# A change to a kernel

A Trainium2 kernel in raw Bass. Each change is traced through the code before it is run; then its result is given, and at the end why.

## The inputs

From the reference program:

~~~python
D_MODEL = 1024
BATCH = 1
SEQ = 128
DEPTH = 4
DEC_BATCH = 1
DEC_SEQ = 256
PAST_LEN = 128
GRID_W = 64
N_MIXERS = 4
Q_BLOCK = 128
RMS_EPS = 1e-6
ROPE_THETA = 10000.0
NEG_INF = -1e30
D_FF = 2816
FFN_RES = 0.5
N_MOD = 9
HEAD_DIM = 64
A_HEADS = 16
A_KV_HEADS = 4
A_WINDOW = 128
B_HEADS = 16
B_KV_HEADS = 4
C_HEADS = 16
C_Q_RANK = 384
C_KV_RANK = 256
C_NOPE = 64
C_ROPE = 32
C_V = 64
C_QK = C_NOPE + C_ROPE
D_HEADS = 16
NA_ROWS = 8
NA_COLS = 16
NA_QCOLS = 16
NA_KCOLS = 2 * NA_COLS
N_A = (DEPTH + 3) // 4
N_B = (DEPTH + 2) // 4
N_C = (DEPTH + 1) // 4
N_D = DEPTH // 4
kernel_name = 'hybrid_diffusion_interleaved_step'
~~~

The reference program's inputs, by name, type and shape:

~~~text
x_prompt: float32 [1, 128, 1024]
x_sample: float32 [1, 256, 1024]
cache_a_k: float32 [1, 1, 128, 4, 64]
cache_a_v: float32 [1, 1, 128, 4, 64]
cache_b_k: float32 [1, 1, 128, 4, 64]
cache_b_v: float32 [1, 1, 128, 4, 64]
cache_c_kv: float32 [1, 1, 128, 256]
cache_c_krope: float32 [1, 1, 128, 32]
cache_d_k: float32 [1, 1, 128, 16, 64]
cache_d_v: float32 [1, 1, 128, 16, 64]
c: float32 [1, 1024]
c_ctx: float32 [1024]
mod_w: float32 [4, 1024, 9216]
mod_b: float32 [4, 9216]
norm_ff1: float32 [4, 1024]
norm_mix: float32 [4, 1024]
norm_ff2: float32 [4, 1024]
ff1_w_gu: float32 [4, 1024, 5632]
ff1_w_down: float32 [4, 2816, 1024]
ff2_w_gu: float32 [4, 1024, 5632]
ff2_w_down: float32 [4, 2816, 1024]
a_w_qkv: float32 [1, 1024, 1536]
a_q_norm: float32 [1, 64]
a_k_norm: float32 [1, 64]
a_sink: float32 [1, 16]
a_w_o: float32 [1, 1024, 1024]
b_w_qkv: float32 [1, 1024, 1536]
b_q_norm: float32 [1, 64]
b_k_norm: float32 [1, 64]
b_w_o: float32 [1, 1024, 1024]
c_w_down: float32 [1, 1024, 672]
c_q_lnorm: float32 [1, 384]
c_kv_lnorm: float32 [1, 256]
c_w_uq: float32 [1, 384, 1536]
c_w_ukv: float32 [1, 256, 2048]
c_q_norm: float32 [1, 96]
c_k_norm: float32 [1, 96]
c_w_o: float32 [1, 1024, 1024]
d_w_qkv: float32 [1, 1024, 3072]
d_q_norm: float32 [1, 64]
d_k_norm: float32 [1, 64]
d_rpb: float32 [1, 16, 15, 31]
d_w_o: float32 [1, 1024, 1024]
~~~

## The kernel

This version passes the check below. Parts that the changes do not touch are left out, as marked.

~~~python
from contextlib import ExitStack
import numpy as np
import concourse.bass as bass
from concourse import mybir
ALU = mybir.AluOpType
ACT = mybir.ActivationFunctionType
AX = mybir.AxisListType
F32 = mybir.dt.float32
F32R = mybir.dt.float32r
P = 128
D = 1024
KD = D // P
N_CTX = 128
N_LAT = 256
N_TOK = N_CTX + N_LAT
TT = N_TOK // P
N_PAST = 128
# ... lines 18 to 21 left out
HD = 64
# ... lines 23 to 27 left out
C_Q_RANK, C_KV_RANK, C_ROPE, C_NOPE = 384, 256, 32, 64
KQ, KC = C_Q_RANK // P, C_KV_RANK // P
C_QK = C_NOPE + C_ROPE
# ... lines 31 to 35 left out
RMS_EPS = 1e-6
# ... lines 37 to 40 left out
GU_CHUNK = KD * 2 * P
DN_STEPS = KD
DN_CHUNK = KF * P
WO_STEPS = KD // 2
# ... lines 45 to 51 stand in the diff
C_UQ_W, C_UKV_W = 2 * C_QK, 2 * 2 * HD
C_UP_CHUNK = KQ * C_UQ_W + KC * C_UKV_W
SLOT = QKV_CHUNK
N_PART = 9
SLABS = ((0, 1), (2, 3, 4), (5, 6, 7), ())
SLAB_SLOTS = 4
# ... lines 58 to 64 stand in the diff
HPG = {"A": 4, "B": 4, "C": 2, "D": 2}
KVPG = {"A": 1, "B": 1, "C": 2, "D": 2}
def stage_kind(s):
    return "ABCD"[(s // 3) % 4] if s % 3 == 1 else "F"
def chunk_base():
    per = {"F": GU_STEPS + DN_STEPS, "A": 4 + WO_STEPS, "B": 4 + WO_STEPS,
           "C": 2 + 8 + WO_STEPS, "D": 8 + WO_STEPS}
    base = [0]
    for s in range(N_STAGE):
        assert base[-1] % 2 == 0
        base.append(base[-1] + per[stage_kind(s)])
    return base
CB = chunk_base()
def first_part(s):
# ... lines 79 to 84 stand in the diff
    def __init__(self, sem, start=0):
        self.sem, self.n, self.at = sem, start, {}
    def mark(self, key, times=1):
        self.at[key] = self.n
        self.n += times
    def after(self, key, i=0):
        return self.at[key] + i + 1
class Chain:
    def __init__(self, eng, s):
        self.eng, self.sem, self.base, self.per, self.i, self.local = eng, s, 0, 0, None, 0
# ... lines 95 to 97 left out
    def link(self, ins):
        ins.then_inc(self.sem, 1)
# ... lines 100 to 106 left out
def qkt_types(kind):
    if kind in "AB":
        return [("q", 0, P), ("q", 1, P), ("k", 0, P)]
    if kind == "D":
        return [("q", 0, P), ("k", 0, P)]
    return [("q", 0, C_QK), ("q", 1, C_QK), ("k", 0, C_QK), ("k", 1, C_QK)]
def build(nc, a, out):
    with ExitStack() as ctx:
        def sb(name, shape, dt=F32):
            return ctx.enter_context(nc.sbuf_tensor(name, shape, dt))[:]
        def sem(name):
            return ctx.enter_context(nc.semaphore(name))
        ps = ctx.enter_context(nc.psum_tensor("ps", [P, 8, 512], F32))[:]
        x = sb("x", [P, KD, N_TOK])
        h_hi = sb("h_hi", [P, KD, N_TOK], F32R)
        h_lo = sb("h_lo", [P, KD, N_TOK], F32R)
        w_raw = [sb(f"w_raw{i}", [P, SLOT]) for i in range(2)]
        w_hi, scaled = [], []
        for i in range(2):
            with ExitStack() as tail:
                tail.enter_context(nc.sbuf_tensor(f"w_hi{i}_chunk", [P, GU_CHUNK], F32R))
                scaled.append(tail.enter_context(nc.sbuf_tensor(f"scaled{i}", [P, D], F32))[:])
            w_hi.append(sb(f"w_hi{i}", [P, SLOT], F32R))
        w_lo = [sb(f"w_lo{i}", [P, SLOT], F32R) for i in range(2)]
# ... lines 131 to 151 left out
        w_split_hi = Count(sem("w_split_hi"))
        w_split_lo = Count(sem("w_split_lo"), 2)
        w_used = Count(sem("w_used"), 2)
        slab_scaled = sem("slab_scaled")
        slab_added = sem("slab_added")
        slab_summed = sem("slab_summed")
        part_turned = sem("part_turned")
        part_read = sem("part_read")
        act_ready = Count(sem("act_ready"), 2)
        x_updated = Count(sem("x_updated"), 2)
        sq_ready = Count(sem("sq_ready"))
        ssq_ready = Count(sem("ssq_ready"), 1)
        silu_ready = Count(sem("silu_ready"))
        act_hi_ready = Count(sem("act_hi_ready"))
        prod_ready = Count(sem("prod_ready"), 2)
        stats_made = Count(sem("stats_made"))
        ms_ready = Count(sem("ms_ready"))
        rstd_ready = Count(sem("rstd_ready"))
        diag_ready = Count(sem("diag_ready"))
        rbc_made = Count(sem("rbc_made"))
# ... lines 172 to 177 stand in the diff
        hrs_ready = Count(sem("hrs_ready"))
        qn_ready = Count(sem("qn_ready"))
        qkt_made = Count(sem("qkt_made"))
        qkt_ready = Count(sem("qkt_ready"))
        s_made = Count(sem("s_made"))
        max_ready = Count(sem("max_ready"))
        exp_ready = Count(sem("exp_ready"))
        pt_made = Count(sem("pt_made"))
        pt_ready = Count(sem("pt_ready"))
        o_made = Count(sem("o_made"))
        o_ready = Count(sem("o_ready"))
        ot_made = Count(sem("ot_made"))
        ot_hi_ready = Count(sem("ot_hi_ready"))
        ot_ready = Count(sem("ot_ready"))
        wo_half = Count(sem("wo_half"))
        c_raw_ready = sem("c_raw_ready")
        c_rstd_ready = Count(sem("c_rstd_ready"))
        kr_ready = Count(sem("kr_ready"))
        c_norm_ready = Count(sem("c_norm_ready"))
# ... lines 197 to 203 left out
        first_unit, kv_sent, n_kv = {}, {}, 0
        sq_ready.mark(-1, KD)
        ssq_ready.mark(-1, KD)
        for s in range(N_STAGE):
# ... lines 208 to 211 left out
            w_used.mark(s, n_chunks)
            if kind == "F":
                for c in (act_ready, silu_ready, act_hi_ready, prod_ready):
                    c.mark(s, GU_STEPS)
            else:
                first_unit[s] = s_made.n
                if kind == "C":
                    for key in ("ms", "kr", "cq"):
                        c_norm_ready.mark(key)
                    c_rstd_ready.mark("ms")
# ... lines 222 to 228 stand in the diff
                    qn_ready.mark((s, g))
                    types = len(qkt_types(kind))
                    qkt_made.mark((s, g), types)
                    qkt_ready.mark((s, g), types)
                    for u in range(len(units(kind))):
                        for c in (s_made, max_ready, exp_ready, pt_made, pt_ready, o_made, o_ready):
                            c.mark((s, g, u))
                    ot_made.mark((s, g))
                    ot_hi_ready.mark((s, g))
                    ot_ready.mark((s, g))
# ... lines 239 to 250 left out
        for kind in "FABCD":
# ... lines 252 to 329 left out
        for kind in "ABCD":
# ... lines 331 to 334 left out
        n_down = {"A": 0, "B": 0, "C": 2, "D": 0}
# ... lines 336 to 352 left out
        def added_to(part, k):
            return (KD - 1) * (part - 1) + k
# ... lines 355 to 477 left out
                            ins = pool.tensor_copy(v["cat"][:, :, h, C_NOPE:C_QK], v["kr"][:])
# ... lines 479 to 491 left out
        def _(pe):
# ... lines 493 to 503 left out
            def norm(s):
# ... lines 505 to 508 left out
                mm.then_inc(stats_made.sem, 1)
# ... lines 510 to 512 left out
            def gu_first(s):
                pe.wait_ge(w_split_lo.sem, w_split_lo.after(s, 0))
                w = [q[0][:, 0:GU_CHUNK].rearrange("p (k u c) -> p k u c", k=KD, u=2) for q in (w_hi, w_lo)]
                for k in range(KD):
                    pe.wait_ge(h_ready.sem, h_ready.after(s, k))
                    for u in range(2):
                        for i, (lh, rh) in enumerate(((w[0], h_hi), (w[0], h_lo), (w[1], h_hi))):
                            mm = pe.matmul(ps[:, u, 0:N_TOK], lh[:, k, u, :], rh[:, k, :],
                                           start=(k == 0 and i == 0), stop=(k == KD - 1 and i == 2))
                mm.then_inc(w_used.sem, 1)
            def gu_step(s, j, par):
                pe.wait_ge(w_split_hi.sem, w_split_hi.after(s, j))
# ... lines 525 to 531 left out
                pe.wait_ge(w_split_lo.sem, w_split_lo.after(s, j))
                for u in range(2):
                    for k in range(KD):
                        mm = pe.matmul(ps[:, 2 * par + u, 0:N_TOK], w[1][:, k, u, :], h_hi[:, k, :],
                                       start=False, stop=(k == KD - 1))
                mm.then_inc(w_used.sem, 1)
            def dn_step(s, m, par, first=False):
                c = GU_STEPS + m
                pe.wait_ge(w_split_hi.sem, w_split_hi.after(s, c))
# ... lines 541 to 544 left out
                for k in range(KF):
                    if first and k >= KF - 2:
                        pe.wait_ge(act_ready.sem, act_ready.after(s, k))
                    for y in (act_hi, act_lo):
                        pe.matmul(ps[:, par, 0:N_TOK], w_hi[par][:, k * P:(k + 1) * P],
                                  y[:, k * N_TOK:(k + 1) * N_TOK], start=(k == 0 and y is act_hi), stop=False)
                pe.wait_ge(w_split_lo.sem, w_split_lo.after(s, c))
                for k in range(KF):
                    mm = pe.matmul(ps[:, par, 0:N_TOK], w_lo[par][:, k * P:(k + 1) * P],
                                   act_hi[:, k * N_TOK:(k + 1) * N_TOK], start=False, stop=(k == KF - 1))
                mm.then_inc(w_used.sem, 1)
            def split_product(bank, cols, left, right, n, rows=P):
                for k in range(n):
                    for i, (lh, rh) in enumerate(((0, 0), (0, 1), (1, 0))):
# ... lines 559 to 611 stand in the diff
                        col = n + (2 if what == "k" else 0)
                        for t in range(4 if what == "k" else TT):
                            mm = pe.transpose(ps[0:w, bank, t * P:(t + 1) * P], v["cat"][:, t, col, :], ident[:])
                    else:
                        at = n * P if what == "q" else HPG[kind] * HD
                        for t in range(TT):
                            mm = pe.transpose(ps[:, bank, t * P:(t + 1) * P], v["qn"][:, t, at:at + P], ident[:])
                    mm.then_inc(qkt_made.sem, 1)
            def scores(s, g, u, uu):
# ... lines 621 to 633 stand in the diff
                for h in heads:
                    if kind == "C":
                        q = v["qt"][0:C_QK, h, t * P:(t + 1) * P]
# ... lines 637 to 641 left out
                    if what == "ctx":
                        mm = pe.matmul(ps[:, bank, h * P:(h + 1) * P], q, k[:, 0:P], start=True, stop=True)
                        if kind != "C" and h == HPG[kind] - 2:
                            chain.link(mm)
                    elif kind == "C":
                        mm = pe.matmul(ps[:, bank, 0:N_LAT + N_PAST], q, k[:, P:P + N_LAT + N_PAST],
                                       start=True, stop=True)
                    else:
                        cache = v["ck"][half, g, :]
                        pe.matmul(ps[:, bank, 0:N_LAT], q, k[:, P:P + N_LAT], start=True, stop=True)
                        mm = pe.matmul(ps[:, bank, N_LAT:N_LAT + N_PAST], q, cache, start=True, stop=True)
                mm.then_inc(s_made.sem, 1)
            def turn_p(s, g, u, uu):
# ... lines 655 to 661 stand in the diff
                                      tiles[kind]["p"][uu % 3][:, n * P:(n + 1) * P], ident[:])
                mm.then_inc(pt_made.sem, 1)
            def values(s, g, u, uu):
                kind = stage_kind(s)
                v = tiles[kind]
                what, h, t = units(kind)[u]
                pt, bank = v["pt"][uu % 2], B_O[uu % 2]
                pe.wait_ge(pt_ready.sem, pt_ready.after((s, g, u)))
                if u >= 2:
                    pe.wait_ge(o_ready.sem, o_ready.at[(s, g, u)] - 1)
                elif g >= 1:
                    pe.wait_ge(ot_ready.sem, ot_ready.after((s, g - 1)))
                def val(t, h):
# ... lines 675 to 681 left out
                    return v["raw"][g % 2][:, t, at:at + HD]
                if what == "ctx":
                    for h in range(HPG[kind]):
                        mm = pe.matmul(ps[:, bank, h * HD:(h + 1) * HD], pt[:, h * P:(h + 1) * P], val(0, h),
                                       start=True, stop=True)
                else:
                    for n in range(3):
                        mm = pe.matmul(ps[:, bank, 0:HD], pt[:, n * P:(n + 1) * P], val(n + 1, h),
                                       start=(n == 0), stop=(n == 2))
                mm.then_inc(o_made.sem, 1)
# ... lines 692 to 699 stand in the diff
                                          tiles[kind]["o"][:, t, n * P:(n + 1) * P], ident[:])
                mm.then_inc(ot_made.sem, 1)
            def compress(s):
                v = tiles["C"]
                for c in range(2):
                    w = C_DOWN_COLS[c]
                    pe.wait_ge(w_split_hi.sem, w_split_hi.after(s, c))
                    pe.wait_ge(w_split_lo.sem, w_split_lo.after(s, c))
                    if c == 0:
                        for k in range(KD):
                            pe.wait_ge(h_ready.sem, h_ready.after(s, k))
                            for t in range(TT):
                                for i, (lh, rh) in enumerate(((h_hi, w_hi), (h_hi, w_lo), (h_lo, w_hi))):
                                    mm = pe.matmul(ps[:, C_BANKS[0][t], 0:w], lh[:, k, t * P:(t + 1) * P],
                                                   rh[0][:, k * w:(k + 1) * w],
                                                   start=(k == 0 and i == 0), stop=(k == KD - 1 and i == 2))
                        mm.then_inc(w_used.sem, 1)
                        continue
                    for t in range(TT):
                        mm = split_product(
# ... lines 720 to 722 left out
                    mm.then_inc(w_used.sem, 1)
                pe.wait_ge(c_norm_ready.sem, c_norm_ready.after("cq"))
                for n in range(KQ + KC):
                    for t in range(TT):
                        mm = pe.transpose(ps[:, CT_BANKS[n], t * P:(t + 1) * P],
                                          v["cdn"][:, t, n * P:(n + 1) * P], ident[:])
                    mm.then_inc(c_t_made, 1)
                pe.wait_ge(c_t_ready, KQ + KC + 1)
# ... lines 731 to 735 left out
            for s in range(N_STAGE):
# ... lines 737 to 757 left out
                            dn_step(s, i + par, par)
                    continue
                n_g, n_u = GROUPS[kind], len(units(kind))
# ... lines 761 to 782 stand in the diff
                    n = n_down[kind] + n_g + c
                    par = n % 2
                    pe.wait_ge(w_split_hi.sem, w_split_hi.after(s, n))
                    pe.wait_ge(w_split_lo.sem, w_split_lo.after(s, n))
                    for b in range(2):
                        pe.wait_ge(x_updated.sem, x_updated.at[s] + 2 * c + b - 1)
                        at = lambda k: slice(k * 2 * P + b * P, k * 2 * P + (b + 1) * P)
                        mm = split_product(b, (0, N_TOK),
                                           lambda i, k: (w_hi, w_lo)[i][par][:, at(k)],
                                           lambda i, k: (v["oT_hi"], v["oT_lo"])[i][:, k, :], KD)
                        mm.then_inc(wo_half.sem if b == 0 else w_used.sem, 1)
        @block.scalar
        def _(act):
            chain = Chain(act, act_step)
            def split_hi(n, par, w):
                act.wait_ge(w_landed[par], landed(n))
                act.wait_ge(w_used.sem, n + par + 1)
                act.activation(w_hi[par][:, 0:w], w_raw[par][:, 0:w], ACT.Copy).then_inc(w_split_hi.sem, 1)
            def modulated_hi(s, k):
                act.wait_ge(xr_ready.sem, xr_ready.after(s, k))
                shift = mod[:, 3 * KD * (s % 3) + k, :]
                act.activation(h_hi[:, k, 0:P], tmp[k % 2][:, 0:P], ACT.Identity, bias=shift[:, 0:1])
# ... lines 805 to 811 stand in the diff
                act.activation(sums[:, 0, :] if k == 0 else scaled[k % 2][:], w, ACT.Copy,
                               scale=cond[:, k, 0:1]).then_inc(slab_scaled, 1)
            def square(s, m, par):
                act.wait_ge(x_updated.sem, x_updated.after(s, m))
                act.activation(sq[par][:], x[:, m, :] if isinstance(m, int) else
                               x[:, bass.ds(m, 1), :].rearrange("p o t -> p (o t)"),
                               ACT.Square).then_inc(sq_ready.sem, 1)
            def gu_step(s, j, par, w_next, part=None, slabs=()):
# ... lines 820 to 825 left out
                act.wait_ge(w_used.sem, w_used.after(s, j))
                act.activation(sil[par][:], ps[:, 2 * par, 0:N_TOK], ACT.Silu).then_inc(silu_ready.sem, 1)
                act.wait_ge(prod_ready.sem, prod_ready.after(s, j))
                act.activation(act_hi[:, bass.ds(j * N_TOK, N_TOK)], prod[par][:],
                               ACT.Copy).then_inc(act_hi_ready.sem, 1)
                scale_next(slabs[2:])
            def dn_step(s, m, par, w_next):
# ... lines 833 to 859 stand in the diff
                for i, (what, n, w) in enumerate(qkt_types(kind)):
                    act.wait_ge(qkt_made.sem, qkt_made.after((s, g), i))
                    dst = v["kt" if what == "k" else "qt"][0:w, n if what == "q" or kind == "C" else 0, :]
                    act.activation(dst, ps[0:w, QKT_BANKS[i], 0:dst.shape[1]], ACT.Copy).then_inc(qkt_ready.sem, 1)
            def probabilities(s, g, u, uu):
                kind = stage_kind(s)
                v = tiles[kind]
                what, h, t = units(kind)[u]
                st, p = v["stat"], v["p"][uu % 3]
                act.wait_ge(max_ready.sem, max_ready.after((s, g, u)))
                if uu >= 3 and uu - 3 >= first_unit[s]:
                    act.wait_ge(pt_made.sem, pt_made.at[(s, g, u)] - 2)
# ... lines 872 to 878 stand in the diff
                    ins = act.activation(st[:, uu % 3, 3, 0:n], st[:, uu % 3, 3, 0:n], ACT.Exp)
                ins.then_inc(exp_ready.sem, 1)
            def p_copy(s, g, u, uu):
                kind = stage_kind(s)
                what, _, _ = units(kind)[u]
                w = P * (HPG[kind] if what == "ctx" else 3)
                act.wait_ge(pt_made.sem, pt_made.after((s, g, u)))
                if uu - 2 >= first_unit[s]:
                    act.wait_ge(o_made.sem, o_made.at[(s, g, u)] - 1)
                act.activation(tiles[kind]["pt"][uu % 2][:, 0:w], ps[:, B_PT[uu % 2], 0:w],
                               ACT.Copy).then_inc(pt_ready.sem, 1)
            def o_hi(s, g):
                kind = stage_kind(s)
                v = tiles[kind]
                act.wait_ge(ot_made.sem, ot_made.after((s, g)))
                for n in range(HPG[kind] // 2):
                    ins = act.activation(v["oT_hi"][:, g * HPG[kind] // 2 + n, :], ps[:, B_O[n], 0:N_TOK], ACT.Copy)
                ins.then_inc(ot_hi_ready.sem, 1)
            def compress(s):
                v = tiles["C"]
                for c in range(2):
                    split_hi(CB[s] + 2 * c, 1 - c, width(s, c + 1))
                    act.wait_ge(w_used.sem, w_used.after(s, c))
# ... lines 902 to 909 left out
                for n in range(KQ + KC):
                    act.wait_ge(c_t_made, n + 1)
                    dst = v["cqT_hi"][:, n, :] if n < KQ else v["ckT_hi"][:, n - KQ, 0:N_TOK]
                    act.activation(dst, ps[:, CT_BANKS[n], 0:N_TOK], ACT.Copy).then_inc(c_hi_ready, 1)
                act.wait_ge(mixer_in, n_loads["C"])
                act.activation(v["ckT_hi"][:, :, N_TOK:N_TOK + N_PAST], v["cache"][:], ACT.Copy).then_inc(c_hi_ready, 1)
            def squares():
                for m in range(KD):
                    if m >= 2:
                        act.wait_ge(ssq_ready.sem, ssq_ready.after(-1, m - 2))
                    act.activation(sq[m % 2][:], x[:, m, :], ACT.Square).then_inc(sq_ready.sem, 1)
# ... lines 921 to 934 left out
            for s in range(N_STAGE):
# ... lines 936 to 938 left out
                if kind == "F":
# ... lines 940 to 953 left out
                    act.wait_ge(slab_added, added_to(first_part(s) + n_parts(s) - 1, KD - 1))
# ... lines 955 to 962 left out
                n_g, n_u, nd = GROUPS[kind], len(units(kind)), n_down[kind]
                def split_chunk(c):
                    if width(s, c):
                        split_hi(CB[s] + c - c % 2, c % 2, width(s, c))
# ... lines 967 to 987 stand in the diff
                        square(s, 2 * c + b, b)
        @block.vector
        def _(dve):
            chain = Chain(dve, dve_step)
            for c in (w_split_lo, prod_ready, act_ready, x_updated):
                dve.sem_inc(c.sem, 2)
            dve.sem_inc(ssq_ready.sem, 1)
            def split_lo(n, par, w):
                dve.wait_ge(w_split_hi.sem, n + par + 1)
                dve.tensor_tensor(w_lo[par][:, 0:w], w_raw[par][:, 0:w], w_hi[par][:, 0:w],
                                  ALU.subtract).then_inc(w_split_lo.sem, 1)
            def modulation(part, n):
# ... lines 1000 to 1002 left out
                for i in range(n):
# ... lines 1004 to 1008 left out
                                                            op0=ALU.add, op1=ALU.mult))
                    if (part + i) % 3 == 2 and stage_kind(q) == "F":
                        chain.link(dve.tensor_scalar(z, z, FFN_RES, None, ALU.mult))
# ... lines 1012 to 1018 stand in the diff
                        ins = dve.tensor_scalar(sums[:, c, :], w, cond[:, k, c:c + 1], None, ALU.mult)
                    else:
                        ins = dve.scalar_tensor_tensor(out=sums[:, c, :], in0=w, scalar=cond[:, k, c:c + 1],
                                                       in1=sums[:, c, :], op0=ALU.mult, op1=ALU.add)
                ins.then_inc(slab_summed, 1)
            def sum_partitions(part, at):
                dve.wait_ge(part_turned, part + 1)
# ... lines 1026 to 1028 left out
            def norm(s):
# ... lines 1030 to 1038 left out
                def low(k):
                    dve.wait_ge(h_hi_ready.sem, h_hi_ready.after(s, k))
                    for c, (i, j) in enumerate(((0, P), (P, N_TOK))):
                        ins = dve.scalar_tensor_tensor(out=h_lo[:, k, i:j], in0=tmp[k % 2][:, i:j],
                                                       scalar=m[:, k, c:c + 1], in1=h_hi[:, k, i:j],
                                                       op0=ALU.add, op1=ALU.subtract)
                    ins.then_inc(h_ready.sem, 1)
                for k in range(KD):
# ... lines 1047 to 1049 left out
                    for c, (i, j) in enumerate(((0, P), (P, N_TOK))):
                        ins = dve.scalar_tensor_tensor(out=tmp[k % 2][:, i:j], in0=x[:, k, i:j],
                                                       scalar=m[:, KD + k, c:c + 1], in1=ps[:, B_NORM, i:j],
                                                       op0=ALU.mult, op1=ALU.mult)
                    ins.then_inc(xr_ready.sem, 1)
# ... lines 1055 to 1060 left out
            def residual(s, m, bank, done, val):
# ... lines 1062 to 1071 left out
                ins.then_inc(x_updated.sem, 1)
# ... lines 1073 to 1114 left out
            def head_norm(s, g):
# ... lines 1116 to 1118 left out
                if kind == "C":
# ... lines 1120 to 1134 left out
                    for t in (1, 2):
# ... lines 1136 to 1151 left out
                        else:
                            ins.then_inc(qn_ready.sem, 1)
# ... lines 1154 to 1157 left out
                nrm = v["nrm"].rearrange("p t (h d) -> p t h d", h=nh)
# ... lines 1159 to 1162 left out
                raw = v["raw"][g % 2][:, :, 0:nh * HD].rearrange("p t (h d) -> p t h d", h=nh)
# ... lines 1164 to 1170 left out
                    dve.tensor_tensor(qn[:], v["nrm"][:], v["g"][:].unsqueeze(1).to_broadcast([P, TT, nh * HD]),
                                      ALU.mult).then_inc(qn_ready.sem, 1)
                    yield
                    return
                chain.link(dve.tensor_tensor(qn[:, 0, 0:nh * HD], v["nrm"][:, 0, :], v["g"][:], ALU.mult))
# ... lines 1176 to 1193 left out
                                                    in1=v["mask"][:].unsqueeze(1).to_broadcast([P, 12, GRID_W]),
                                                    op0=ALU.mult, op1=ALU.add))
            def maximum(s, g, u, uu):
# ... lines 1197 to 1203 stand in the diff
                if kind == "A" and what == "lat":
                    blk = ps[:, bank, (2 - t) * P:(3 - t) * P]
                    chain.link(dve.tensor_tensor(blk, blk, v["mask"][:, t - 1, :], ALU.add))
                if kind == "D" and what == "lat":
                    blk = ps[:, bank, 0:N_LAT].rearrange("p (r c) -> p r c", c=GRID_W)
# ... lines 1209 to 1224 left out
            def o_copy(s, g, u, uu):
# ... lines 1226 to 1228 left out
                st = v["stat"][:, uu % 3]
# ... lines 1230 to 1235 left out
                dve.tensor_tensor(dst, o, r.unsqueeze(2).to_broadcast([P, n, HD]), ALU.mult).then_inc(o_ready.sem, 1)
            def inverse(s, g, u, uu):
# ... lines 1238 to 1240 left out
                st = v["stat"][:, uu % 3]
                n = HPG[kind] if what == "ctx" else 1
                dve.wait_ge(exp_ready.sem, exp_ready.after((s, g, u)))
# ... lines 1244 to 1246 left out
            def o_lo(s, g):
                kind = stage_kind(s)
                v = tiles[kind]
                dve.wait_ge(ot_hi_ready.sem, ot_hi_ready.after((s, g)))
                for n in range(HPG[kind] // 2):
                    k = g * HPG[kind] // 2 + n
                    ins = dve.tensor_tensor(v["oT_lo"][:, k, :], ps[:, B_O[n], 0:N_TOK], v["oT_hi"][:, k, :],
                                            ALU.subtract)
                ins.then_inc(ot_ready.sem, 1)
            def compress(s):
                v = tiles["C"]
# ... lines 1258 to 1280 left out
                dve.tensor_tensor(v["ckT_lo"][:, :, N_TOK:N_TOK + N_PAST], v["cache"][:],
                                  v["ckT_hi"][:, :, N_TOK:N_TOK + N_PAST], ALU.subtract).then_inc(c_t_ready, 1)
# ... lines 1283 to 1302 left out
            for s in range(N_STAGE):
# ... lines 1304 to 1337 left out
                n_g, n_u, nd = GROUPS[kind], len(units(kind)), n_down[kind]
                def split_chunk(c):
                    if width(s, c):
                        split_lo(CB[s] + c - c % 2, c % 2, width(s, c))
                mixer_constants(s)
                if kind == "C":
                    compress(s)
                split_chunk(nd + 1)
# ... lines 1346 to 1370 stand in the diff
                        m = 2 * c + b
                        if b == 0:
                            residual(s, m, b, wo_half.sem, wo_half.after(s, c))
                        else:
                            residual(s, m, b, w_used.sem, w_used.after(s, nd + n_g + c))
                        add_squares(s, m, b)
def kernel(**inputs):
# ... lines 1378 to 1399 left out
    def qkv(w, heads, kv_heads, groups):
        w = w.reshape(KD, P, -1)
        nq, nk = heads * HD, kv_heads * HD
        parts = [w[:, :, i:i + n].reshape(KD, P, groups, n // groups)
                 for i, n in ((0, nq), (nq, nk), (nq + nk, nk))]
        return np.concatenate(parts, axis=3).transpose(2, 1, 0, 3).reshape(groups, P, QKV_CHUNK)
# ... lines 1406 to 1416 left out
    for kind in "ab":
# ... lines 1418 to 1457 left out
    arrays, ins = {}, {}
# ... lines 1459 to 1461 left out
        ins[name] = nc.dram_tensor(f"in_{name}", v.shape, F32, kind="ExternalInput").ap()
# ... lines 1463 to 1473 left out
~~~

## The check

Each version is built for the chip and then run in the instruction-level simulator with its race detector on. The run must end, and the outputs must be finite and agree with the reference within bounds. A version can fail by a data race, a semaphore race, a deadlock, NaN or inf, wrong values, a read of memory that it has not written, or a refusal by the build. The simulator fills memory that was never written with NaN and refuses most reads of bytes that still belong to an earlier tile. The race detector takes semaphore waits and drains, with what follows from them, as order. Queue order serves between TensorE's matmuls and transposes, except in the row-tile case below; on another engine it does not order a compute instruction's write after an earlier compute instruction's read, whatever the distance. It also counts as data races, when nothing orders them, two engines on one PSUM bank and 32-partition quadrant, reads included; two matmuls from different row tiles of one tiling mode into one bank and quadrant; and two Pool instructions in which different Q7 cores both read or both write the same 16 partitions, the cores being counted from each operand's start partition. A wait on an engine's compute instruction covers its earlier compute instructions. Most reads of SBUF or PSUM bytes last written under another tensor's name are refused, padding included.

## Change 1, to the kernel above

~~~diff
--- before.py
+++ after.py
@@ -45,7 +45,7 @@
 WO_CHUNK = KD * 2 * P
 QKV_W = 384
 QKV_CHUNK = KD * QKV_W
-QKT_BANKS = (6, 7, 5, 3)
+QKT_BANKS = (2, 4, 0, 1)
 C_BANKS = ((0, 1, 2), (3, 6, 7))
 CT_BANKS = (0, 1, 2, 3, 5)
 C_DOWN_COLS = (C_Q_RANK, C_KV_RANK + C_ROPE)
@@ -58,7 +58,8 @@
 BOOT_BATCH, BOOT_SLOTS = 4, 4
 B_NORM = 3
 B_PART = 4
-B_S = (0, 1, 2)
+B_S = (0, 1)
+B_P = (2, 4)
 B_O = (3, 5)
 B_PT = (6, 7)
 GROUPS = {"A": 4, "B": 4, "C": 8, "D": 8}
@@ -79,6 +80,10 @@
     return N_PART * (s // 3) + (3 if s % 3 == 0 else 8)
 def n_parts(s):
     return 5 if s % 3 == 0 else 4 if s + 1 < N_STAGE else 1
+def proj_tiles(kind):
+    return 4 if kind == "C" else TT
+def proj_bank(g, t):
+    return t if g == 0 else B_P[t % 2]
 def units(kind):
     return [("ctx", None, 0)] + [("lat", h, t) for h in range(HPG[kind]) for t in (1, 2)]
 class Count:
@@ -172,6 +177,7 @@
         xr_ready = Count(sem("xr_ready"))
         h_hi_ready = Count(sem("h_hi_ready"))
         h_ready = Count(sem("h_ready"))
+        proj_made = Count(sem("proj_made"))
         raw_ready = Count(sem("raw_ready"))
         rsq_ready = Count(sem("rsq_ready"))
         hms_ready = Count(sem("hms_ready"))
@@ -222,7 +228,8 @@
                 for g in range(GROUPS[kind]):
                     if kind == "C":
                         kr_ready.mark((s, g))
-                    raw_ready.mark((s, g))
+                    proj_made.mark((s, g), proj_tiles(kind) - 1)
+                    raw_ready.mark((s, g), proj_tiles(kind))
                     rsq_ready.mark((s, g))
                     hms_ready.mark((s, g))
                     hrs_ready.mark((s, g))
@@ -559,53 +566,52 @@
                         mm = pe.matmul(ps[0:rows, bank, cols[0]:cols[1]], left(lh, k), right(rh, k),
                                        start=(k == 0 and i == 0), stop=(k == n - 1 and i == 2))
                 return mm
-            def projection(s, g):
+            def project(s, g, t, k):
                 kind = stage_kind(s)
                 v = tiles[kind]
+                par = (n_down[kind] + g) % 2
+                rh = (w_hi[par], w_lo[par])
+                if kind != "C":
+                    parts = [((h_hi, h_lo), 0, QKV_W, 0, KD)]
+                else:
+                    parts = [((v["ckT_hi"], v["ckT_lo"]), KQ * C_UQ_W, C_UKV_W, C_UQ_W, KC)]
+                    if t < TT:
+                        parts = [((v["cqT_hi"], v["cqT_lo"]), 0, C_UQ_W, 0, KQ)] + parts
+                for lh, at, w, col, n in parts:
+                    for k1 in range(n) if k is None else (k,):
+                        for i, (x1, x2) in enumerate(((0, 0), (0, 1), (1, 0))):
+                            mm = pe.matmul(ps[:, proj_bank(g, t), col:col + w], lh[x1][:, k1, t * P:(t + 1) * P],
+                                           rh[x2][:, at + k1 * w:at + (k1 + 1) * w],
+                                           start=(k1 == 0 and i == 0), stop=(k1 == n - 1 and i == 2))
+                if k is None or k == KD - 1:
+                    mm.then_inc(*((w_used.sem, 1) if t == proj_tiles(kind) - 1 else (proj_made.sem, 1)))
+            def projection(s, g, t):
+                kind = stage_kind(s)
                 c = n_down[kind] + g
-                par = c % 2
+                if t == 0:
+                    pe.wait_ge(w_split_hi.sem, w_split_hi.after(s, c))
+                    pe.wait_ge(w_split_lo.sem, w_split_lo.after(s, c))
+                if t >= 2:
+                    pe.wait_ge(raw_ready.sem, raw_ready.after((s, g), t - 2))
+                else:
+                    pe.wait_ge(raw_ready.sem, raw_ready.after((s, g - 1), proj_tiles(kind) - 1))
+                project(s, g, t, None)
+            def first_projection(s):
+                kind = stage_kind(s)
+                c = n_down[kind]
                 pe.wait_ge(w_split_hi.sem, w_split_hi.after(s, c))
                 pe.wait_ge(w_split_lo.sem, w_split_lo.after(s, c))
-                if g >= 2:
-                    pe.wait_ge(exp_ready.sem, exp_ready.after((s, g - 2, len(units(kind)) - 1)))
-                    pe.wait_ge(ot_ready.sem, ot_ready.after((s, g - 2)))
-                if g >= 1:
-                    pe.wait_ge(raw_ready.sem, raw_ready.after((s, g - 1)))
-                    pe.wait_ge(qkt_ready.sem, qkt_ready.after((s, g - 1), len(qkt_types(kind)) - 1))
-                if kind != "C" and g == 0:
-                    for k in range(KD):
+                for k in (None,) if kind == "C" else range(KD):
+                    if k is not None:
                         pe.wait_ge(h_ready.sem, h_ready.after(s, k))
-                        for t in range(TT):
-                            for i, (lh, rh) in enumerate(((h_hi, w_hi), (h_hi, w_lo), (h_lo, w_hi))):
-                                mm = pe.matmul(ps[:, t, 0:QKV_W], lh[:, k, t * P:(t + 1) * P],
-                                               rh[par][:, k * QKV_W:(k + 1) * QKV_W],
-                                               start=(k == 0 and i == 0), stop=(k == KD - 1 and i == 2))
-                elif kind != "C":
-                    for t in range(TT):
-                        mm = split_product(
-                            t, (0, QKV_W),
-                            lambda i, k: (h_hi, h_lo)[i][:, k, t * P:(t + 1) * P],
-                            lambda i, k: (w_hi, w_lo)[i][par][:, k * QKV_W:(k + 1) * QKV_W], KD)
-                else:
-                    for t in range(4):
-                        if t < TT:
-                            split_product(
-                                t, (0, C_UQ_W),
-                                lambda i, k: (v["cqT_hi"], v["cqT_lo"])[i][:, k, t * P:(t + 1) * P],
-                                lambda i, k: (w_hi, w_lo)[i][par][:, k * C_UQ_W:(k + 1) * C_UQ_W], KQ)
-                        at = KQ * C_UQ_W
-                        mm = split_product(
-                            t, (C_UQ_W, C_UQ_W + C_UKV_W),
-                            lambda i, k: (v["ckT_hi"], v["ckT_lo"])[i][:, k, t * P:(t + 1) * P],
-                            lambda i, k: (w_hi, w_lo)[i][par][:, at + k * C_UKV_W:at + (k + 1) * C_UKV_W], KC)
-                mm.then_inc(w_used.sem, 1)
+                    for t in range(proj_tiles(kind)):
+                        project(s, 0, t, k)
             def turn_qk(s, g):
                 kind = stage_kind(s)
                 v = tiles[kind]
                 pe.wait_ge(qn_ready.sem, qn_ready.after((s, g)))
                 if g >= 1:
-                    n = len(units(kind))
-                    pe.wait_ge(o_ready.sem, o_ready.after((s, g - 1, n - 1)))
+                    pe.wait_ge(exp_ready.sem, exp_ready.after((s, g - 1, len(units(kind)) - 1)))
                 for i, (what, n, w) in enumerate(qkt_types(kind)):
                     bank = QKT_BANKS[i]
                     if kind == "C":
@@ -621,13 +627,11 @@
                 kind = stage_kind(s)
                 v = tiles[kind]
                 what, h, t = units(kind)[u]
-                bank = B_S[uu % 3]
+                bank = B_S[uu % 2]
                 if u == 0:
                     pe.wait_ge(qkt_ready.sem, qkt_ready.after((s, g), len(qkt_types(kind)) - 1))
-                if uu >= 3:
-                    pe.wait_ge(exp_ready.sem, exp_ready.at[(s, g, u)] - 2)
-                if g + 1 < GROUPS[kind]:
-                    pe.wait_ge(raw_ready.sem, raw_ready.after((s, g + 1)))
+                if uu - 2 >= first_unit[s]:
+                    pe.wait_ge(exp_ready.sem, exp_ready.at[(s, g, u)] - 1)
                 heads = (h,)
                 if what == "ctx":
                     heads = sorted(range(HPG[kind]), key=lambda h: h % 2)
@@ -655,7 +659,7 @@
                 kind = stage_kind(s)
                 what, _, _ = units(kind)[u]
                 pe.wait_ge(exp_ready.sem, exp_ready.after((s, g, u)))
-                if u >= 2:
+                if uu - 2 >= first_unit[s]:
                     pe.wait_ge(pt_ready.sem, pt_ready.at[(s, g, u)] - 1)
                 for n in range(HPG[kind] if what == "ctx" else 3):
                     mm = pe.transpose(ps[:, B_PT[uu % 2], n * P:(n + 1) * P],
@@ -692,8 +696,6 @@
             def turn_o(s, g):
                 kind = stage_kind(s)
                 pe.wait_ge(o_ready.sem, o_ready.after((s, g, len(units(kind)) - 1)))
-                if g + 1 < GROUPS[kind]:
-                    pe.wait_ge(qkt_ready.sem, qkt_ready.after((s, g + 1), len(qkt_types(kind)) - 1))
                 for n in range(HPG[kind] // 2):
                     for t in range(TT):
                         mm = pe.transpose(ps[:, B_O[n], t * P:(t + 1) * P],
@@ -761,22 +763,28 @@
                 pe.wait_ge(mixer_in, n_loads[kind])
                 if kind == "C":
                     compress(s)
-                projection(s, 0)
+                first_projection(s)
                 turn_qk(s, 0)
                 for g in range(n_g):
-                    if g + 1 < n_g:
-                        projection(s, g + 1)
+                    more = g + 1 < n_g
                     for u in range(n_u + 3):
+                        if u == n_u + 1 and more:
+                            turn_qk(s, g + 1)
                         if u < n_u:
                             scores(s, g, u, uu + u)
+                        if u == 1 and g >= 1:
+                            turn_o(s, g - 1)
+                        if u < 2 and more:
+                            projection(s, g + 1, u)
                         if 2 <= u < n_u + 2:
                             turn_p(s, g, u - 2, uu + u - 2)
+                        if u == 2 and more:
+                            for t in range(2, proj_tiles(kind)):
+                                projection(s, g + 1, t)
                         if u >= 3:
                             values(s, g, u - 3, uu + u - 3)
                     uu += n_u
-                    if g + 1 < n_g:
-                        turn_qk(s, g + 1)
-                    turn_o(s, g)
+                turn_o(s, n_g - 1)
                 pe.wait_ge(ot_ready.sem, ot_ready.after((s, n_g - 1)))
                 v = tiles[kind]
                 for c in range(WO_STEPS):
@@ -805,7 +813,10 @@
                 act.activation(h_hi[:, k, P:N_TOK], tmp[k % 2][:, P:N_TOK], ACT.Identity,
                                bias=shift[:, 1:2]).then_inc(h_hi_ready.sem, 1)
             def scale_slab(part, k, w, sums):
-                if k == 0:
+                if k == 0 and isinstance(part, int) and part < 3:
+                    if part == 2:
+                        act.wait_ge(part_turned, 1)
+                elif k == 0:
                     act.wait_ge(part_turned, part)
                 elif k > 2:
                     act.wait_ge(slab_added, added_to(part, k - 2))
@@ -833,27 +844,35 @@
                 if w_next:
                     split_hi(CB[s] + GU_STEPS + m + 1 - (1 - par), 1 - par, w_next)
                 square(s, m, par)
-            def raw(s, g):
+            def raw(s, g, t):
                 kind = stage_kind(s)
                 v = tiles[kind]
-                act.wait_ge(w_used.sem, w_used.after(s, n_down[kind] + g))
-                if g >= 2 and kind != "C":
+                last = t == proj_tiles(kind) - 1
+                if last:
+                    act.wait_ge(w_used.sem, w_used.after(s, n_down[kind] + g))
+                else:
+                    act.wait_ge(proj_made.sem, proj_made.after((s, g), t))
+                if t == 0 and g >= 2 and kind != "C":
                     act.wait_ge(kv_out, kv_sent[s, g - 1])
+                bank = ps[:, proj_bank(g, t), :]
                 if kind != "C":
                     nn = (HPG[kind] + KVPG[kind]) * HD
-                    act.activation(v["raw"][g % 2][:], ps[:, 0:TT, 0:QKV_W], ACT.Copy).then_inc(raw_ready.sem, 1)
-                    act.wait_ge(raw_ready.sem, raw_ready.after((s, g)))
-                    act.activation(v["nrm"][:], v["raw"][g % 2][:, :, 0:nn], ACT.Square).then_inc(rsq_ready.sem, 1)
+                    act.activation(v["raw"][g % 2][:, t, :], bank[:, 0:QKV_W], ACT.Copy).then_inc(raw_ready.sem, 1)
+                    if last:
+                        act.wait_ge(raw_ready.sem, raw_ready.after((s, g), t))
+                        act.activation(v["nrm"][:], v["raw"][g % 2][:, :, 0:nn], ACT.Square).then_inc(rsq_ready.sem, 1)
                     return
-                act.wait_ge(kr_ready.sem, kr_ready.after((s, g)))
-                kv = ps[:, 0:4, C_UQ_W:C_UQ_W + C_UKV_W].rearrange("p t (h x d) -> p t h x d", h=2, x=2)
-                act.activation(v["cat"][:, 0:TT, 0:2, :].rearrange("p t h d -> p t (h d)"),
-                               ps[:, 0:TT, 0:C_UQ_W], ACT.Copy)
-                act.activation(v["v"][g % 2].rearrange("p t (h d) -> p t h d", h=2), kv[:, :, :, 1, :], ACT.Copy)
-                act.activation(v["cat"][:, :, 2:4, 0:C_NOPE], kv[:, :, :, 0, :], ACT.Copy).then_inc(raw_ready.sem, 1)
-                act.wait_ge(raw_ready.sem, raw_ready.after((s, g)))
-                act.activation(v["sqc"][:, 0:TT, 0:2, :], v["cat"][:, 0:TT, 0:2, :], ACT.Square)
-                act.activation(v["sqc"][:, :, 2:4, :], v["cat"][:, :, 2:4, :], ACT.Square).then_inc(rsq_ready.sem, 1)
+                if t == 0:
+                    act.wait_ge(kr_ready.sem, kr_ready.after((s, g)))
+                kv = bank[:, C_UQ_W:C_UQ_W + C_UKV_W].rearrange("p (h x d) -> p h x d", h=2, x=2)
+                if t < TT:
+                    act.activation(v["cat"][:, t, 0:2, :].rearrange("p h d -> p (h d)"), bank[:, 0:C_UQ_W], ACT.Copy)
+                act.activation(v["v"][g % 2][:, t, :].rearrange("p (h d) -> p h d", h=2), kv[:, :, 1, :], ACT.Copy)
+                act.activation(v["cat"][:, t, 2:4, 0:C_NOPE], kv[:, :, 0, :], ACT.Copy).then_inc(raw_ready.sem, 1)
+                if last:
+                    act.wait_ge(raw_ready.sem, raw_ready.after((s, g), t))
+                    act.activation(v["sqc"][:, 0:TT, 0:2, :], v["cat"][:, 0:TT, 0:2, :], ACT.Square)
+                    act.activation(v["sqc"][:, :, 2:4, :], v["cat"][:, :, 2:4, :], ACT.Square).then_inc(rsq_ready.sem, 1)
             def qk_copies(s, g):
                 kind = stage_kind(s)
                 v = tiles[kind]
@@ -872,7 +891,7 @@
                 n = HPG[kind] if what == "ctx" else 1
                 w = P if what == "ctx" else N_LAT + N_PAST
                 for i in range(n):
-                    ins = act.activation(p[:, i * w:(i + 1) * w], ps[:, B_S[uu % 3], i * w:(i + 1) * w], ACT.Exp,
+                    ins = act.activation(p[:, i * w:(i + 1) * w], ps[:, B_S[uu % 2], i * w:(i + 1) * w], ACT.Exp,
                                          bias=st[:, uu % 3, 1, i:i + 1], scale=scale_of[kind],
                                          accum_out=st[:, uu % 3, 2, i:i + 1])
                 if kind == "A":
@@ -967,21 +986,29 @@
                 if kind == "C":
                     compress(s)
                 split_chunk(nd + 1)
-                raw(s, 0)
+                for t in range(proj_tiles(kind)):
+                    raw(s, 0, t)
                 qk_copies(s, 0)
                 for g in range(n_g):
-                    if g + 1 < n_g:
-                        split_chunk(nd + g + 2)
-                        raw(s, g + 1)
+                    more = g + 1 < n_g
                     for u in range(n_u + 2):
+                        if u == n_u + 1 and more:
+                            qk_copies(s, g + 1)
                         if u < n_u:
                             probabilities(s, g, u, uu + u)
+                        if u == 1 and g >= 1:
+                            o_hi(s, g - 1)
+                        if u < 2 and more:
+                            raw(s, g + 1, u)
+                        if u == 1 and more:
+                            split_chunk(nd + g + 2)
                         if u >= 2:
                             p_copy(s, g, u - 2, uu + u - 2)
+                        if u == 2 and more:
+                            for t in range(2, proj_tiles(kind)):
+                                raw(s, g + 1, t)
                     uu += n_u
-                    if g + 1 < n_g:
-                        qk_copies(s, g + 1)
-                    o_hi(s, g)
+                o_hi(s, n_g - 1)
                 for c in range(WO_STEPS):
                     split_chunk(nd + n_g + c + 1)
                     for b in range(2):
@@ -1012,7 +1039,10 @@
             def sum_slab(part, k, w, sums, kinds=(1,)):
                 if k > 0:
                     dve.wait_ge(slab_summed, summed_to(part, k - 1))
-                elif not isinstance(part, int) or part > 0:
+                elif isinstance(part, int) and part < 3:
+                    if part == 2:
+                        dve.wait_ge(part_turned, 1)
+                else:
                     dve.wait_ge(part_turned, part)
                 for c in kinds:
                     if k == 0:
@@ -1197,7 +1227,7 @@
                 kind = stage_kind(s)
                 v = tiles[kind]
                 what, h, t = units(kind)[u]
-                bank, st = B_S[uu % 3], v["stat"]
+                bank, st = B_S[uu % 2], v["stat"]
                 dve.wait_ge(s_made.sem, s_made.after((s, g, u)))
                 n = HPG[kind] if what == "ctx" else 1
                 w = P if what == "ctx" else N_LAT + N_PAST
@@ -1346,25 +1376,28 @@
                 for _ in head_norm(s, 0):
                     pass
                 for g in range(n_g):
-                    ahead = iter(())
-                    if g + 1 < n_g:
-                        split_chunk(nd + g + 2)
-                        ahead = head_norm(s, g + 1)
+                    more = g + 1 < n_g
+                    ahead = head_norm(s, g + 1) if more else iter(())
                     if kind == "D":
                         head_bias(s, g)
                     for u in range(n_u + 3):
+                        if u == n_u + 1:
+                            for _ in ahead:
+                                pass
                         if u < n_u:
                             maximum(s, g, u, uu + u)
+                        if u == 1 and g >= 1:
+                            o_lo(s, g - 1)
                         if 1 <= u <= n_u:
                             inverse(s, g, u - 1, uu + u - 1)
                         if u >= 3:
                             o_copy(s, g, u - 3, uu + u - 3)
-                        if u >= 1:
+                        if u == 2 and more:
+                            split_chunk(nd + g + 2)
+                        if u >= 3:
                             next(ahead, None)
-                    for _ in ahead:
-                        pass
                     uu += n_u
-                    o_lo(s, g)
+                o_lo(s, n_g - 1)
                 for c in range(WO_STEPS):
                     split_chunk(nd + n_g + c + 1)
                     for b in range(2):
~~~

### Trace

1. Hunks in order.
- `QKT_BANKS` becomes (2, 4, 0, 1); `B_S` (0, 1); new `B_P` (2, 4); `B_O` (3, 5) and `B_PT` (6, 7) stay.
- `proj_tiles`, `proj_bank`: group 0 uses banks 0 to 3, later groups use 2 and 4.
- New semaphore `proj_made`; `raw_ready` now counts once per tile.
- `project`, `projection`, `first_projection` replace the old projection. `turn_qk`, `scores`, `turn_p`, `turn_o` get different waits.
- The PE loop interleaves the next group's projection and delays `turn_o`.
- ACT: `scale_slab` k = 0 waits are relaxed for parts below 3, `raw` runs per tile, and the loop order changes.
- DVE: `sum_slab` k = 0 waits are relaxed likewise, `maximum` uses two banks, and the loop order changes.

2. Bank reuse at group 0. `first_projection` writes banks 0..2 (0..3 for C). `turn_qk(s, 0)` then writes 2, 4, 0 (and 1), after `qn_ready`, which follows the normalisation of raw data that ACT copied out of those banks. Scores at u = 0 wait for the last `qkt_ready`, so the copies out of 2, 4, 0, 1 are finished before bank 0 or 1 takes scores. `projection(s, 1, 0)` into bank 2 follows that wait in PE's queue, as does t = 1 into bank 4. This closes.

3. Bank reuse within a group. With `uu - 2 >= first_unit[s]`, scores wait for `exp_ready.at - 1`, a value that counts unit uu-2 as done: at = n gives n-1 increments, units 0..n-2. The exponential follows the maximum, so DVE's reads are covered too. Projection t = 2 into bank 2 waits for raw t = 0. For t = 0 the wait is the previous group's last raw. `turn_qk(s, g + 1)` goes into banks 0 and 1 after the last `exp_ready` of g, and into 2 and 4 after `qn_ready` of g+1. Closed.

4. Could the mixer loop deadlock? Take kind A, n_u = 9, g = 0. PE u = 0: scores 0, projection tile 0; u = 1: scores 1, tile 1; u = 2: scores 2 (exp 0), turn_p 0, tile 2 (raw 0). ACT: u = 0 prob 0, raw 0; u = 1 prob 1, raw 1, split; u = 2 prob 2, p_copy 0, raw 2. DVE gives the maxima, splits at u = 2, and reaches head normalisation at u = 3, after raw 2. At u = 10 PE asks for `qn_ready`; DVE runs out `ahead` at u = 10 before o_copy 7, having needed only values up to 6 at u = 9. ACT's `qk_copies` at u = 10 precede p_copy 8; PE issues turn_qk at u = 10 before turn_p 8 has been copied, having done turn_p 8 in that same trip later. No cycle appears.

5. A middle trip, D with n_u = 5, g = 3. `turn_o(s, 2)` at u = 1 waits for the last o_copy of group 2, which DVE issued in its u = 7 trip. ACT `o_hi` and DVE `o_lo` are both at u = 1, and values 0 at u = 3 wait for `ot_ready`. On the final group, `turn_o(s, n_g - 1)` comes after the loop on all three engines. For C, tiles 2 and 3 alternate banks 2 and 4. The double buffers `v["v"][g % 2]` and `v["raw"][g % 2]` are refilled after the values of g-1, which precede the projection on PE. The skill's PSUM page says matmuls complete in program order, so `proj_made` covers them. Closed.

6. Weight chunks. ACT's `split_chunk(nd + g + 2)` at u = 1 overwrites the parity of chunk nd+g, whose projection finished in the earlier loop, and `split_hi` waits for `w_used`. DVE's low split at u = 2 waits for the high split. This closes on printed lines.

7. `raw_ready.mark((s, g), proj_tiles(kind))` changes the meaning of `raw_ready.after((s, g))`: with the default i = 0 it now names the first tile only. Does any left-out reader, such as the KV store that feeds `kv_out`, use that default? Those lines are left out, so no finding rests on them.

8. Boot slabs. Does ACT scale part 0? `added_to(part, k)` is `(KD - 1) * (part - 1) + k`, that is 7·(part-1)+k, so the first seven adds belong to part 1. ACT therefore scales parts 1 and 2 among the boot parts, and the explicit `if part == 2:` agrees. Before, part 2 at k = 0 waited for `part_turned` 2; now for 1. Part 1 waited for 1 and now waits for nothing.

9. Is `sums` free? The caller passes it. Part 2 waiting for turn 1 fits two buffers, with part 2 reusing part 0's. The allocation and calls are left out, so this remains open. With a single buffer it would race at part 1.

10. Is `scaled` free? The printed write is `sums[:, 0, :] if k == 0 else scaled[k % 2][:]`, two buffers whatever the part. Part 1: k = 1 fills scaled[1], k = 2 scaled[0], …, k = 6 scaled[0], k = 7 scaled[1]. The only guard is `elif k > 2`, waiting `added_to(part, k - 2)`. At part 1, k = 7 that is 5, so adds 6 and 7 are not known to be done.

11. Next, part 2. k = 0 waits `part_turned` 1, which concerns part 0 only, and writes sums. k = 1 takes neither branch and overwrites scaled[1], which add 7 of part 1 may still be reading. k = 2 overwrites scaled[0] before add 6 is known done. The first later wait is k = 3, `added_to(2, 1)` = 8, after both writes. Before the change `part_turned` 2 covered this: PE turns part 1 only after its sums are complete, hence after all seven adds.

12. Could another wait close it? `sum_slab` on DVE concerns column 1 and `slab_summed`, not `slab_added`. The printed `act.wait_ge(slab_added, added_to(first_part(s) + n_parts(s) - 1, KD - 1))` stands inside the stage loop, after boot. A landed slab orders the slab's bytes, not `scaled`, and part 2's slabs need not wait for part 1's adds. The adder is likely another engine than ACT: it is signalled by `slab_scaled` and answers with `slab_added`; the Trainium skill's overview says engines run in parallel and meet only through semaphores. The boot loop on ACT is left out, but it needed no such wait before.

13. Weighing. The attention pipeline's bank changes close on their waits, and no deadlock was found. The relaxed k = 0 wait kept the sums argument in view but removed the only printed cover for the two `scaled` buffers at part 2, k = 1 and k = 2. That write after read falls in the boot, before any stage, so it is met first; the possible one-tile meaning of `raw_ready` in left-out readers comes second. The forecast is a data race on `scaled`, subject only to an unseen wait in the boot loop.

Verdict before the run: it fails with a data race (chance of passing: 23 in 100).

### Result

The version failed with a data race.

~~~text
RaceCondition: Single-core race (core 0)
WRITE(scaled1) without proper synchronization with prior op READ(scaled1) which is Pool instruction #14, but this WRITE is only synchronized with Pool instructions through #12.
Prior Instruction I-1596 :  PL TensorTensor wait:S[slab_added]>=6 out=[dt.float32@w_raw1_set:[[3072, 128], [1, 1024]]] in=[dt.float32@w_raw1_set:[[3072, 128], [1, 1024]], dt.float32@scaled1_set:[[1024, 128], [1, 1024]]] op=AluOpType.add  update:S[slab_added]++1
Current Instruction I-14658 : ACT Activation wait:S[boot_landed0]>=32 out=[dt.float32@scaled1_set:[[1024, 128], [1, 1024]]] in=[dt.float32@boot0_set+1024:[[4096, 128], [1, 1024]], 0, dt.float32@cond_set+2:[[16, 128], [1, 1]], 0] func=ActivationFunctionType.Copy  update:S[slab_scaled]++1
~~~

## Trying a fix

Step 11 found it: the ACT write of `scaled1` is part 2, k = 1 (`cond_set+2`); the Pool add waiting for `slab_added` 6 is add 7. Pool #12 is likely add 5. ACT must wait for 7, `added_to(2, 0)`; `added_to(2, k - 2)` gives only 6.

~~~diff
--- before.py
+++ after.py
@@ -819,4 +819,6 @@
                 elif k == 0:
                     act.wait_ge(part_turned, part)
+                elif k == 1 and isinstance(part, int) and part == 2:
+                    act.wait_ge(slab_added, added_to(part, 0))
                 elif k > 2:
                     act.wait_ge(slab_added, added_to(part, k - 2))
~~~

Waiting for add 7 frees `scaled[1]`, and since add 6 comes earlier it frees `scaled[0]` for k = 2. Add 7 needs only part 1's slabs, which ACT likely scales earlier, so no cycle is expected. The relaxed k = 0 wait remains. The main risk is a fault the boot race hid, above all a left-out reader that takes `raw_ready.after((s, g))` for the whole group. Chance of passing: 70 in 100.

The patched version passed the check.

The run confirms that waiting for 7 at k = 1 cures the fault in the simulator (the patched version was not run on a chip); k = 2 is covered because it comes later in ACT's queue. The k = 0 write may still start after turn 1; only the overlap of k = 1 and later scaling with adds 6 and 7 is given up. The feared `raw_ready` reader did not fail the check. The reading of Pool #12 and ACT's boot order rested on left-out lines, as "likely" says.

## Why change 1 failed

The deciding rule is the check's: a write must be ordered after an earlier read on another engine by semaphore waits or drains, or by what follows from them. Before the change, `act.wait_ge(part_turned, part)` protected both `scaled` buffers, likely because a turn follows the finished sums. A chip could be harmed: the Trainium skill's overview says engines run in parallel and meet only through semaphores, so the new slab could replace data still being added.

The trace in hindsight. The forecast was right. Steps 10 and 11 decided it, and they hold. Step 9 left the sums buffers open and step 7 the default index of `raw_ready`; the patched version changes neither and passes the check, so neither fails it. Step 12 guessed at the left-out boot loop; the message shows only `boot_landed0` on the ACT write, and the reported race shows that no unseen wait covered the pair. Its separate adding engine is Pool.

To carry over. When a wait is relaxed, list every buffer it covered and find the order that still covers each: here the wait before the k = 0 write of the sums also guarded the two scratch buffers carried over from the preceding part.
